# A change to a kernel

A Trainium2 kernel in raw Bass. Each change is traced through the code before it is run; then its result is given, and at the end why.

## The inputs

From the reference program:

~~~python
D_MODEL = 1024
BATCH = 1
SEQ = 1024
DEPTH = 1
DEC_BATCH = 8
DEC_SEQ = 8
PAST_LEN = 2048
PAGE_SIZE = 128
HEAD_DIM = 64
N_RWKV_HEADS = 8
RWKV_WIDTH = N_RWKV_HEADS * HEAD_DIM
N_Q_HEADS = 8
N_KV_HEADS = 2
GROUP = N_Q_HEADS // N_KV_HEADS
ATT_WIDTH = N_Q_HEADS * HEAD_DIM
KV_WIDTH = N_KV_HEADS * HEAD_DIM
MIX_WIDTH = RWKV_WIDTH + ATT_WIDTH
DECAY_LORA = 64
AAA_LORA = 64
GATE_LORA = 128
RWKV_COLS = 3 * RWKV_WIDTH + DECAY_LORA + AAA_LORA + GATE_LORA
IN_COLS = RWKV_COLS + ATT_WIDTH + 2 * KV_WIDTH
RWKV_SPLITS = (RWKV_WIDTH, 2 * RWKV_WIDTH, 3 * RWKV_WIDTH,
               3 * RWKV_WIDTH + DECAY_LORA, 3 * RWKV_WIDTH + DECAY_LORA + AAA_LORA)
WINDOW = 128
ROPE_THETA = 500000.0
ROPE_DIM = HEAD_DIM // 4
D_FF = 2816
N_ADA = 9
NORM_EPS = 1e-5
LNX_EPS = 64e-5
NEG_INF = -1e30
kernel_name = 'hymba_rwkv7_swa_sink_macaron_adaln_step'
~~~

The reference program's inputs, by name, type and shape:

~~~text
x_prompt: float32 [1, 1024, 1024]
x_sample: float32 [8, 8, 1024]
c_prompt: float32 [1, 1024]
c_sample: float32 [8, 1024]
state_wkv: float32 [1, 8, 8, 64, 64]
state_shift: float32 [1, 8, 1792]
cache_k: float32 [1, 8, 128, 2, 64]
cache_v: float32 [1, 8, 128, 2, 64]
w_ada: float32 [1, 1024, 9216]
b_ada: float32 [1, 9216]
norm_ffn1: float32 [1, 1024]
ffn1_w_gu: float32 [1, 1024, 5632]
ffn1_w_down: float32 [1, 2816, 1024]
norm_mix: float32 [1, 1024]
w_in: float32 [1, 1024, 2560]
mu_shift: float32 [1, 1792]
rwkv_w0: float32 [1, 512]
rwkv_w2: float32 [1, 64, 512]
rwkv_a0: float32 [1, 512]
rwkv_a2: float32 [1, 64, 512]
rwkv_g2: float32 [1, 128, 512]
rwkv_k_k: float32 [1, 512]
rwkv_k_a: float32 [1, 512]
rwkv_r_k: float32 [1, 8, 64]
ln_x_w: float32 [1, 512]
ln_x_b: float32 [1, 512]
attn_sinks: float32 [1, 8]
w_out: float32 [1, 1024, 1024]
norm_ffn2: float32 [1, 1024]
ffn2_w_gu: float32 [1, 1024, 5632]
ffn2_w_down: float32 [1, 2816, 1024]
norm_final: float32 [1024]
~~~

## The kernel

This version passes the check below. Parts that the changes do not touch are left out, as marked.

~~~python
from contextlib import ExitStack
import numpy as np
import concourse.bass as bass
from concourse import mybir
F32 = mybir.dt.float32
F32R = mybir.dt.float32r
ALU = mybir.AluOpType
ACT = mybir.ActivationFunctionType
AX = mybir.AxisListType
P = 128
D = 1024
KD = D // P
NP_TOK = 1024
NSEQ = 8
TSEQ = 8
NS_TOK = NSEQ * TSEQ
T = NP_TOK + NS_TOK
# ... lines 18 to 21 left out
PAIRS = RW // P
U_COLS = 1792
UC = U_COLS // P
WINDOW = 128
# ... lines 26 to 35 left out
    at, out = 0, {}
# ... lines 37 to 43 left out
KB = 1024
TB = T * 4
CONST_AT = BASE
X_AT = BASE + 17 * KB
HH_AT = X_AT + KD * TB
HL_AT = HH_AT + KD * TB
WT_AT = HL_AT + KD * TB
# ... lines 51 to 55 left out
TW_U = 384
KEPT_AT = WT_AT + 60 * KB + 25088
def up32(n):
    return (n + 31) // 32 * 32
# ... lines 60 to 70 left out
    before, upto = lo[:, None] < lc[None, :], lo[:, None] <= lc[None, :]
# ... lines 72 to 95 left out
def scan_keep():
    keep = np.ones((P, T), np.float32)
# ... lines 98 to 106 left out
        for part in range(2):
# ... lines 108 to 117 left out
class Core:
    def __init__(self, nc, dram, ctx):
        self.nc, self.dram, self.ctx = nc, dram, ctx
        self.phase_sems = []
        self.psum = [ctx.enter_context(nc.psum_tensor(f"bank{i}", [P, 512], F32)) for i in range(8)]
# ... lines 123 to 139 left out
        self.u = self.at("u", U_AT, [P, UC, T])
        self.shift_rows = self.at("shift_rows", KEPT_AT, [P, P])
        self.last_rows = self.at("last_rows", KEPT_AT + 512, [P, P])
        self.prev = self.at("prev", KEPT_AT + 1024, [P, NSEQ * UC])
        self.last = self.at("last", KEPT_AT + 1536, [P, 9, UC])
# ... lines 145 to 153 stand in the diff
        return self.nc.alloc_sbuf_tensor_at(name, shape, dt, offset=off)
    def c(self, name):
        a, n = CONST_COL[name]
        return self.const[:, a:a + n]
    def sem(self, name):
        sem = self.nc.alloc_semaphore(name)
        self.phase_sems.append(sem)
        return sem
    def release(self, keep=()):
        self.nc.clear_and_free_semaphores([s for s in self.phase_sems if s not in keep])
        self.nc.all_engine_barrier()
        self.phase_sems = list(keep)
# ... lines 166 to 175 left out
def load_and_modulate(k):
# ... lines 177 to 192 left out
        k.sem(n) for n in ("ada_used", "ada_mm", "ada_rows", "ada_turned", "ada_free"))
    mods_done = k.sem("mods_done")
    w_ada_view = d["w_ada"][0].rearrange("(q k p) (i n) -> q p i k n", p=P, k=2, n=D)
    with k.nc.Block() as block:
# ... lines 197 to 216 left out
        def _(pool):
            xv = d["x_prompt"][0].rearrange("(i j p) n -> j p i n", p=P, j=2)
            for j in range(2):
                pool.dma_start(x_in[j][:], xv[j][:, 0]).then_inc(x_in_done[j], 16)
            with pool.Fori(1, NP_TOK // P // 2) as i:
                for j in range(2):
                    pool.wait_ge(xt_mm, 2 * i + j - 1)
                    pool.dma_start(x_in[j][:], xv[j][:, bass.ds(i, 1)].rearrange("p o n -> p (o n)")
                                   ).then_inc(x_in_done[j], 16)
            pool.wait_ge(xt_mm, NP_TOK // P - 1)
            pool.dma_start(x_in[0][0:NS_TOK, :], d["x_sample"].rearrange("s t n -> (s t) n")).then_inc(x_in_done[0], 16)
# ... lines 228 to 244 left out
        def _(pe):
            ident = k.c("ident")
# ... lines 247 to 311 left out
class Norm:
# ... lines 313 to 322 left out
        (self.sq_done, self.sq_used, self.root_done, self.t_done, self.hi_done, self.lo_done) = (
            k.sem(f"{name}_{n}") for n in ("sq_done", "sq_used", "root_done", "t_done", "hi_done", "lo_done"))
# ... lines 325 to 341 left out
    def act_heads(self, act, t):
        a, n = self.spans(t)
        for c in range(KD):
            act.wait_ge(self.t_done, KD * t + c + 1)
            act.activation(self.k.hh[:, c, a:a + n], self.t[c % 4][:, 0:n], ACT.Identity,
                           bias=self.k.mod(self.i_shift, c)).then_inc(self.hi_done, 1)
# ... lines 348 to 412 left out
        ins = pe.matmul(out, wl, rh, start=False, stop=(n == last))
# ... lines 414 to 422 left out
    ins = dve.scalar_tensor_tensor(x[:, a:a + np_], bank[:, 0:np_], gate[:, 0:1], x[:, a:a + np_], ALU.mult, ALU.add)
    if np_ < n:
        ins = dve.tensor_tensor(per_seq(scratch), per_seq(bank[:, np_:n]), over_tokens(gate[:, 1:9]), ALU.mult)
# ... lines 426 to 515 left out
        def _(act):
            act.sem_inc(gate_free, 2)
            norm.act(act)
            norm.wait_all(act)
            with act.Fori(0, NGRP) as g:
                for u in range(NU):
                    n = TILES[u % NT][1]
                    act.wait_ge(gate_mm, NU * g + u + 1)
                    act.wait_ge(up_free, NU * g + u + 1)
                    act.activation(silu[u % 2][:, 0:n], k.psum[2 * (u % 2)][:, 0:n], ACT.Silu).then_inc(gate_free, 1)
# ... lines 526 to 576 left out
def stream_product(k, name, at, sections, rhs_hi, rhs_lo, split):
# ... lines 578 to 583 left out
    def run(eng, body, after_first=None):
        base = 0
# ... lines 586 to 590 left out
    with k.nc.Block() as block:
        @block.sync
        def _(sp):
            def body(g, i, load, evac):
                for j in range(2):
                    sp.wait_ge(lo_done, 2 * g + j + 1)
                    load(sp, raw[j], i, j, raw_in[j])
            run(sp, body)
        @block.gpsimd
        def _(pool):
            pool.sem_inc(lo_done, 2)
            def body(g, i, load, evac):
                for j in range(2):
                    pool.wait_ge(hi_done, 2 * g + j + 1)
                    pool.tensor_tensor(lo[j][:], raw[j][:], hi[j][:].bitcast(F32), ALU.subtract).then_inc(lo_done, 1)
            run(pool, body, lambda: split.pool(pool))
# ... lines 607 to 621 left out
        def _(act):
            def body(g, i, load, evac):
                for j in range(2):
                    act.wait_ge(raw_in[j], 16 * dmas * (g + 1))
                    act.wait_ge(mm_done, 6 * g + 3 * j + 3)
                    act.copy(hi[j][:], raw[j][:]).then_inc(hi_done, 1)
            run(act, body, lambda: split.restore_x(act))
        @block.vector
        def _(dve):
            dve.sem_inc(bank_free, 6)
            split.dve(dve)
            dve.wait_ge(split.x_back, 16)
            def body(g, i, load, evac):
                for j in range(2):
                    for t in range(NT):
                        dve.wait_ge(mm_done, 6 * g + 3 * j + t + 7)
                        evac(dve, i, j, t, k.psum[3 * j + t]).then_inc(bank_free, 1)
            run(dve, body)
QKV_AT = X_AT
R1_AT = X_AT + 6 * TB
U_AT = WT_AT
R2_AT = U_AT + 60 * KB
# ... lines 644 to 650 stand in the diff
    wu = w[:, 0:U_COLS].rearrange("(k p) (f n) -> p f k n", p=P, n=P)
    wq = w[:, U_COLS:U_COLS + RW].rearrange("(k p) (h c n) -> p c k h n", p=P, h=2, n=HD)
    wkv = w[:, U_COLS + RW:].rearrange("(k p) (f n) -> p f k n", p=P, n=P)
    norm = Norm(k, "mix", 3, U_AT, 0)
# ... lines 655 to 657 left out
    sq = [k.at(f"kk_sq{j}", X_AT + 6 * TB + TB * j, [P, T]) for j in range(2)]
    cos, sin = k.at("cos", X_AT + 6 * TB, [P, T]), k.at("sin", X_AT + 7 * TB, [P, T])
# ... lines 660 to 665 stand in the diff
    q_free, u_free, evac_done, z_done = (k.sem(f"w_in_{n}") for n in ("q_free", "u_free", "evac_done", "z_done"))
    shift_in, prev_mm, prev_done, last_mm, last_done = (
        k.sem(f"sh_{n}") for n in ("shift_in", "prev_mm", "prev_done", "last_mm", "last_done"))
    sq_done, ss_mm, ss_done, root_done = (k.sem(f"kk_{n}") for n in ("sq_done", "ss_mm", "ss_done", "root_done"))
# ... lines 670 to 679 stand in the diff
    def at(n, t):
        return 2 * t + n + 1 if n < 2 else NT * n + t + 1
    def bank(n, t):
        return k.psum[3 + t] if n == 1 else k.psum[t]
    def slot(n, t):
        return NT * (n - N_QKV) + t
# ... lines 686 to 692 stand in the diff
            def load(n):
                f, j = WIN_ORDER[n], n % 2
# ... lines 695 to 707 left out
            sp.wait_ge(norm.lo_done, NT)
            sp.wait_ge(spilled, 16)
# ... lines 710 to 715 stand in the diff
                if c >= 2:
                    sp.wait_ge(roped, c - 1)
                for r in (0, HD):
                    for half in (0, 8):
                        sp.dma_start(rot[c % 2][r + half:r + half + 8, :], k.qkv[r + 8 - half:r + 16 - half, c, :]
                                     ).then_inc(rot_in[c % 2], 16)
            exchange(0)
            for n in range(4, NC):
# ... lines 724 to 726 left out
                if n == 8:
                    for src, dst in (("cache_k", "sample_k"), ("cache_v", "sample_v")):
                        sp.dma_start(d[dst][0, :, 0:WINDOW - TSEQ].rearrange("s w h n -> s (w h n)"),
                                     d[src][0, :, TSEQ:WINDOW].rearrange("s w h n -> s (w h n)")).then_inc(k.cache_out, 16)
                    sp.wait_ge(rows_done, 1)
                    sp.dma_start(d["prompt_k"][0, 0].rearrange("w h n -> w (h n)"), k.k_rows[:]).then_inc(k.cache_out, 16)
# ... lines 733 to 738 stand in the diff
            sp.dma_start(d["sample_shift"][0].rearrange("s (c p) -> (s c) p", p=P), k.last_rows[UC:UC + NR, :]
                         ).then_inc(k.shift_out, 16)
        @block.gpsimd
        def _(pool):
            pool.dma_start(d["x_spill"], k.x[:]).then_inc(spilled, 16)
            for j in range(2):
                pool.memset(rot[j][:], 0.0).then_inc(zeroed, 1)
            for n in range(NC):
# ... lines 747 to 752 stand in the diff
                j, (a, width) = n % 2, TILES[t]
                if 2 <= n <= N_QKV:
                    pe.wait_ge(q_free, at(n - 1 if n > 2 else 0, t))
                elif n > N_QKV:
# ... lines 757 to 760 left out
            def key_sums(m):
                pe.wait_ge(sq_done, m + 1)
                sums_to_rows(k, pe, bank_t[0], m, sq[m % 2]).then_inc(ss_mm, 1)
            def values_and_sinks():
                pe.wait_ge(q_free, NT * N_QKV)
                for g in range(2):
                    for i in range(4):
# ... lines 768 to 799 stand in the diff
                b, cp = ATT_UNITS[u]
                pe.wait_ge(t_done, 2 * u + 2)
                if u:
# ... lines 803 to 808 stand in the diff
                        ins = pe.matmul(bank_o[r, 0:2 * WINDOW], v_tok[:, b - 1 + w, r], probT[:, w, h],
                                        start=(w == ws[0]), stop=(w == 1))
                ins.then_inc(o_mm, 1)
# ... lines 812 to 828 stand in the diff
            for t in range(NT):
# ... lines 830 to 841 left out
            pe.wait_ge(o_done, NA)
            pe.transpose(k.psum[7][0:9 * UC, 0:P], k.last[:].rearrange("p s c -> p (s c)"), k.c("ident")).then_inc(last_mm, 1)
        @block.scalar
        def _(act):
            def evac(n, t):
# ... lines 847 to 849 left out
                if f >= UC:
# ... lines 851 to 853 left out
                    else:
                        act.copy(dst, src[:, 0:width]).then_inc(q_free, 1)
# ... lines 856 to 861 stand in the diff
                if t < 2:
                    ins = act.copy(k.edge[:, f, t:t + 1], src[:, width - 1:width])
                else:
                    act.copy(k.last[:, 0, f:f + 1], src[:, TAIL - 1:TAIL])
                    ins = act.copy(k.last[:, 1:9, f], src[:, TAIL + TSEQ - 1:width:TSEQ])
                ins.then_inc(evac_done, 1)
            def key_square(m):
                if m >= 2:
                    act.wait_ge(ss_mm, m - 1)
                act.activation(sq[m % 2][:], k.u[:, 4 + m, :], ACT.Square, scale=k.p2("rwkv_k_k", m)).then_inc(sq_done, 1)
            def values_and_sinks():
# ... lines 873 to 882 stand in the diff
                act.activation(k.es[j], k.es[j], ACT.Exp)
                for i in range(4):
                    p = prob[j][:, i // 2, i % 2, keys(b)]
                    ins = act.activation(p, p, ACT.Exp, bias=k.neg_mx[j][:, i:i + 1], accum_out=k.sums[j][:, i:i + 1])
                ins.then_inc(exp_done, 1)
            def copy_turned(u):
                b = ATT_UNITS[u][0]
                act.wait_ge(t_mm, u + 1)
# ... lines 891 to 923 stand in the diff
            norm.wait_all(act)
# ... lines 925 to 935 left out
            act.copy(k.last_rows[0:9 * UC, :], k.psum[7][0:9 * UC, 0:P]).then_inc(last_done, 1)
        @block.vector
        def _(dve):
# ... lines 939 to 944 left out
            def add_previous(n, t):
                f, (a, width) = WIN_ORDER[n], TILES[t]
                z, src, mu = k.u[:, f], bank(n, t), k.p2("mu_shift", f)
                dve.wait_ge(evac_done, NT * (n - N_QKV) + t + 1)
# ... lines 949 to 956 left out
                if t == 2:
# ... lines 958 to 960 left out
                    dve.scalar_tensor_tensor(z[:, NP_TOK:T:TSEQ], k.prev[:, f:NR:UC], mu, z[:, NP_TOK:T:TSEQ],
                                             ALU.mult, ALU.add).then_inc(z_done, 1)
# ... lines 963 to 968 left out
            def rope(c):
# ... lines 970 to 973 left out
                dve.tensor_tensor(k.qkv[:, c], k.qkv[:, c], cos[:], ALU.mult)
                dve.drain()
# ... lines 976 to 982 stand in the diff
                if u >= 2:
# ... lines 984 to 991 stand in the diff
                dve.tensor_scalar(k.neg_mx[j], k.mx[j], -1.0, None, ALU.mult).then_inc(max_done, 1)
            def normalised(u):
                b, j = ATT_UNITS[u][0], u % 2
                dve.wait_ge(exp_done, u + 1)
                dve.tensor_tensor(k.sums[j], k.sums[j], k.es[j], ALU.add)
                dve.drain()
                dve.reciprocal(k.sums[j], k.sums[j])
                dve.drain()
# ... lines 1000 to 1002 left out
                ins.then_inc(norm_done, 1)
# ... lines 1004 to 1012 left out
            dve.drain().then_inc(prev_done, 1)
            for n in range(NC):
                if n >= N_QKV:
# ... lines 1016 to 1168 stand in the diff
    for t, (a, n) in enumerate(UTILES):
        ins = pe.matmul(bank[32 * t:32 * t + 8, 0:n], k.c("to_rows")[:, 8 * m:8 * m + 8], sq[:, a:a + n],
# ... lines 1171 to 1177 left out
        ins = row_to_heads(k, pe, banks[t], m, t, rows)
    return ins
def rwkv_keys(k):
# ... lines 1181 to 1187 left out
    keep = k.at("keep", o, [P, T]); o += TB
# ... lines 1189 to 1195 left out
    kf_done, sum_done, exp_done, bonus_in, bonus_mm, bonus_done, a_done, scaled = (
        k.sem(f"pr_{n}") for n in ("kf_done", "sum_done", "exp_done", "bonus_in", "bonus_mm", "bonus_done", "a_done",
# ... lines 1198 to 1207 left out
    with k.nc.Block() as block:
        @block.sync
        def _(sp):
# ... lines 1211 to 1216 stand in the diff
                t, m = UNITS[i]
                a, n = UTILES[t]
# ... lines 1219 to 1246 left out
        def _(act):
            def rates(i):
                t, m = UNITS[i]
                act.wait_ge(lora_mm, i + 1)
                for h, (dst, bias) in enumerate(((k.dec, "rwkv_w0"), (k.bb, "rwkv_a0"))):
                    act.activation(cut(dst, m, t), k.psum[2 * (i % 2) + h][:, 0:UTILES[t][1]], ACT.Sigmoid,
                                   bias=k.p2(bias, m)).then_inc(lora_used, 1)
            def key_factor(i):
                t, m = UNITS[i]
                act.wait_ge(lora_used, 2 * i + 2)
                act.activation(cut(k.bon, m, t), cut(k.bb, m, t), ACT.Identity, scale=k.p2("rwkv_k_a", m),
                               bias=k.one_ka[:, m:m + 1]).then_inc(kf_done, 1)
# ... lines 1259 to 1339 left out
        def _(pool):
            for i, (t, m) in enumerate(UNITS):
                n = UTILES[t][1]
                b, kz, rz = cut(k.bb, m, t), cut(k.u, 4 + m, t), cut(k.u, m, t)
                pool.wait_ge(bonus_in, i + 1)
                pool.wait_ge(exp_done, i + 1)
                pool.tensor_tensor(b, b, inv[i % 2][:, 0:n], ALU.mult)
                pool.tensor_tensor(kz, kz, inv[i % 2][:, 0:n], ALU.mult)
                pool.tensor_tensor(rz, rz, prd[i % 2][:, 0:n], ALU.mult).then_inc(scaled, 1)
# ... lines 1349 to 1373 left out
def gather(act, st, views):
    a, r, b, _, _ = views
    act.copy(st.ar[:, :, 0:HD], a)
    act.copy(st.ar[:, :, HD:P], r)
    for dst, src in ((st.a_bd, a), (st.b_bd, b)):
        for h in range(2):
            rows = slice(HD * h, HD * h + HD)
            ins = act.copy(dst[rows, :, HD * h:HD * h + HD], src[rows])
    return ins
def gather_kv(pool, st, views):
    for dst, src in ((st.k_bd, views[3]), (st.x, views[4])):
        for h in range(2):
            rows = slice(HD * h, HD * h + HD)
            ins = pool.tensor_copy(dst[rows, :, HD * h:HD * h + HD], src[rows])
    ins.then_inc(st.kv_in, 1)
def head_blocks(act, dst, src):
    for h in range(2):
        rows = slice(HD * h, HD * h + HD)
        ins = act.copy(dst[rows, :, HD * h:HD * h + HD], src[rows])
# ... lines 1393 to 1426 left out
        ins = four(st.bank[0], st.x, st.tt)
# ... lines 1428 to 1443 left out
        dve.tensor_tensor(st.t[:], st.t[:], over_pairs(k.c("ident")), ALU.add)
        dve.drain()
        dve.tensor_tensor(st.tt[:], st.tt[:], over_pairs(k.c("ident")), ALU.add).then_inc(st.dve, 1)
# ... lines 1447 to 1453 left out
        ins = dve.tensor_tensor(st.tt[:], st.tt[:], pair4(st.bank[0][:]), ALU.add)
# ... lines 1455 to 1474 left out
HALVES = (slice(0, HD), slice(HD, P))
# ... lines 1476 to 1522 left out
    bank_w, bank_u, bank_o, bank_s = k.psum[4:8]
# ... lines 1524 to 1538 left out
        def _(pool):
            pool.memset(state[:], 0.0).then_inc(state_zero, 1)
            st = k.streams[0]
            for t in (st.a_bd, st.b_bd, st.k_bd, st.x, st.lt, st.lak):
                pool.memset(t[:], 0.0).then_inc(zeroed, 1)
# ... lines 1544 to 1647 left out
                dve.tensor_tensor(st.t[:], st.t[:], folded("ident"), ALU.add)
                dve.tensor_copy(cs.k_tok[:], half(st.bank[0], 1))
                dve.drain()
                dve.tensor_tensor(cs.tt[:], cs.tt[:], folded("ident"), ALU.add).then_inc(st.dve, 1)
# ... lines 1652 to 1722 left out
        def _(sp):
            sp.wait_ge(wkv_rows, 1)
            sp.dma_start(k.dram["prompt_wkv"][0, 0].rearrange("g i j -> i g j"), wkv_rows_t[0:HD]).then_inc(wkv_out, 16)
            sp.wait_ge(wkv_out, 16)
# ... lines 1727 to 1732 left out
    rows = k.at("s_rows", o, [P, NSEQ, P]); o += 4096
# ... lines 1734 to 1738 left out
    zeroed, rows_in, sq_mm, sq_done, a_done, w_mm, w_done, u_mm, u_done, o_mm, o_done, up_mm, up_done, back_mm, back_done, out_sem = (
        k.sem(f"ss_{n}") for n in ("zeroed", "rows_in", "sq_mm", "sq_done", "a_done", "w_mm", "w_done", "u_mm", "u_done",
                                   "o_mm", "o_done", "up_mm", "up_done", "back_mm", "back_done", "out"))
# ... lines 1742 to 1750 left out
        def _(sp):
            sp.wait_ge(zeroed, 2)
            for m in range(PAIRS):
                if m >= 1:
                    sp.wait_ge(sq_mm, m)
                for h in range(2):
                    sp.dma_start(rows[HD * h:HD * h + HD, :, HD * h:HD * h + HD], state_v[m, h]).then_inc(rows_in, 16)
                if m >= 2:
                    store(sp, m - 2)
            store(sp, PAIRS - 2)
            store(sp, PAIRS - 1)
            sp.wait_ge(out_sem, 32 * PAIRS)
        @block.gpsimd
        def _(pool):
            for t in (rows, a_seq):
                pool.memset(t[:], 0.0).then_inc(zeroed, 1)
            pool.drain()
            gather_kv(pool, st, sample_views(k))
# ... lines 1769 to 1880 left out
    rows = k.at("gn_rows", R2_AT + 2 * TB, [P, TW_U])
# ... lines 1882 to 1889 left out
        def _(sp):
            sp.dma_start(g2[:], k.dram["rwkv_g2"][0]).then_inc(g2_in, 16)
# ... lines 1892 to 1953 left out
        def _(act):
            for m in range(PAIRS):
                act.wait_ge(dev_done, m + 1)
                if m >= 2:
                    act.wait_ge(var_mm, m - 1)
                act.activation(sq[m % 2][:], o(m), ACT.Square).then_inc(sq_done, 1)
            act.wait_ge(var_done, 1)
            act.activation(rows[0:72, :], rows[0:72, :], ACT.Sqrt).then_inc(root_done, 1)
            for m in range(PAIRS):
                act.wait_ge(scaled, m + 1)
                act.activation(o(m), o(m), ACT.Identity, scale=k.p2("ln_x_w", m), bias=k.p2("ln_x_b", m)
                               ).then_inc(affine_done, 1)
        @block.gpsimd
        def _(pool):
            for m in range(PAIRS):
                pool.wait_ge(affine_done, m + 1)
                pool.tensor_tensor(o(m), o(m), k.bon[:, m], ALU.add).then_inc(bonus_done, 1)
# ... lines 1971 to 2020 left out
def store_output(k):
    x_now = [k.at(f"x_now{j}", WT_AT + 4096 * j, [P, KD, P]) for j in range(2)]
    rows = [k.at(f"y_rows{j}", WT_AT + 4096 * (2 + j), [P, D]) for j in range(2)]
    squares = k.at("y_squares", WT_AT + 4096 * 4, [P, D])
    weight = k.at("y_weight", WT_AT + 4096 * 5, [P, D])
    sums = [k.at(f"y_sums{j}", WT_AT + 4096 * 6 + 32 * j, [P, 4]) for j in range(2)]
    weight_in, now_done, turned, sq_done, sum_done, root_done, rows_done = (
# ... lines 2028 to 2038 left out
    with k.nc.Block() as block:
        @block.vector
        def _(dve):
# ... lines 2042 to 2045 left out
            def tile(i, j, n, n_next):
# ... lines 2047 to 2049 left out
                dve.tensor_tensor(sums[j][0:n, 2:3], sums[j][0:n, 0:1], sums[j][0:n, 1:2], ALU.add).then_inc(sum_done, 1)
                dve.wait_ge(root_done, 2 * i + j + 1)
                dve.reciprocal(sums[j][0:n, 3:4], sums[j][0:n, 3:4])
                dve.drain()
# ... lines 2054 to 2058 left out
                ins.then_inc(rows_done, 1)
            dve.sem_inc(rows_done, 2)
# ... lines 2061 to 2064 left out
        def _(pe):
            def tile(i, j, n, n_next):
                pe.wait_ge(now_done, 2 * i + j + 1)
                pe.wait_ge(rows_done, 2 * i + j + 1)
                for c in range(KD):
                    ins = pe.transpose(k.psum[2 * j + c // 4][0:n, P * (c % 4):P * (c % 4) + P], x_now[j][:, c, 0:n],
                                       k.c("ident"))
                ins.then_inc(turned, 1)
            pe.sem_inc(turned, 2)
            tiles(pe, tile)
        @block.scalar
        def _(act):
            def tile(i, j, n, n_next):
                act.wait_ge(turned, 2 * i + j + 3)
                for h in range(2):
                    ins = act.activation(squares[0:n, 512 * h:512 * h + 512], k.psum[2 * j + h][0:n, :], ACT.Square,
                                         accum_out=sums[j][0:n, h:h + 1])
# ... lines 2082 to 2085 left out
                act.drain()
            tiles(act, tile)
        @block.sync
        def _(sp):
# ... lines 2090 to 2093 left out
            with sp.Fori(0, NTT // 2) as i:
                for j in range(2):
                    sp.wait_ge(rows_done, 2 * i + j + 3)
                    sp.dma_start(yv[j][:, bass.ds(i, 1)].rearrange("p o n -> p (o n)"), rows[j][:]).then_inc(y_out[j], 16)
            sp.wait_ge(rows_done, NTT + 3)
# ... lines 2099 to 2105 stand in the diff
        ("sample_k", [1, NSEQ, WINDOW, 2, HD]), ("sample_v", [1, NSEQ, WINDOW, 2, HD])]
def build(nc, dram):
    with ExitStack() as ctx:
        k = Core(nc, dram, ctx)
# ... lines 2110 to 2117 stand in the diff
        rwkv_finish(k)
        output_projection(k)
        k.release(keep=(k.cache_out,))
        ffn(k, "f2", dram["ffn2_w_gu"], dram["ffn2_w_down"], 6)
        store_output(k)
def kernel(**inputs):
# ... lines 2124 to 2128 left out
    arrays, dram = {}, {}
    for name, value in given.items():
        a = np.ascontiguousarray(value)
        arrays[f"in_{name}"] = a
        dram[name] = nc.dram_tensor(f"in_{name}", a.shape, mybir.dt.from_np(a.dtype), kind="ExternalInput").ap()
    for name, shape in OUTS:
        dram[name] = nc.dram_tensor(f"out_{name}", shape, F32, kind="ExternalOutput").ap()
    dram["x_spill"] = nc.dram_tensor("x_spill", [P, KD, T], F32, kind="Internal").ap()
# ... lines 2137 to 2139 left out
~~~

## The check

Each version is built for the chip and then run in the instruction-level simulator with its race detector on. The run must end, and the outputs must be finite and agree with the reference within bounds. A version can fail by a data race, a semaphore race, a deadlock, NaN or inf, wrong values, a read of memory that it has not written, or a refusal by the build. The simulator fills memory that was never written with NaN and refuses most reads of bytes that still belong to an earlier tile.

## Change 1, to the kernel above

~~~diff
--- before.py
+++ after.py
@@ -145,9 +145,10 @@
         self.edge = self.at("edge", KEPT_AT + 2048, [P, UC, 2])
         self.kk_rows = self.at("kk_rows", KEPT_AT + 2176, [P, TW_U])
         self.k_rows = self.at("k_rows", KEPT_AT + 3712, [P, P])
-        small = self.at("att_small", KEPT_AT + 4224, [P, 48])
+        small = self.at("att_small", KEPT_AT + 4224, [P, 56])
         self.mx, self.neg_mx, self.sums, self.es = ([small[:, 16 * j + 4 * i:16 * j + 4 * i + 4] for j in range(2)] for i in range(4))
         self.sink_p, self.sink_row = small[:, 32:40], small[0:1, 40:48]
+        self.sink_s, self.sink4 = small[:, 48:52], small[0:4, 52:54]
         self.qkv = self.at("qkv", QKV_AT, [P, 6, T])
     def at(self, name, off, shape, dt=F32):
         assert off % 4 == 0 and off + 4 * int(np.prod(shape[1:])) <= END, name
@@ -644,7 +645,10 @@
 WIN_ORDER = [14, 15, 16, 17, 18, 19, 12, 13, 4, 5, 6, 7, 0, 1, 2, 3, 8, 9, 10, 11]
 N_QKV = 6
 ATT_UNITS = [(b, cp) for b in range(NP_TOK // WINDOW) for cp in range(2)]
+SAMPLE = 6
+ATT_UNITS.insert(SAMPLE, (None, None))
 NA = len(ATT_UNITS)
+NK = WINDOW + TSEQ
 def input_projection(k):
     d = k.dram
     w = d["w_in"][0]
@@ -660,6 +664,9 @@
     prob = [k.at(f"prob{j}", X_AT + 6 * TB + 4096 * j, [P, 2, 2, 2 * WINDOW]) for j in range(2)]
     rot = [k.at(f"rot{j}", U_AT + (8 + j) * TB, [P, T]) for j in range(2)]
     probT = k.at("probT", U_AT + 10 * TB, [P, 2, 2, 2 * WINDOW])
+    kc, k_old, v_cache, v_new = (k.at(n, U_AT + j * TB, [P, NSEQ, P]) for j, n in enumerate(("kc", "k_old", "v_cache", "v_new")))
+    q_new = k.at("q_new", U_AT + 9 * TB, [P, NSEQ, 4 * TSEQ])
+    k_new = k.at("k_new", U_AT + 9 * TB + 1024, [P, P])
     v_tok = k.at("v_tok", U_AT + 11 * TB, [P, NP_TOK // WINDOW, P])
     raw_in = [k.sem(f"w_in_raw_in{j}") for j in range(2)]
     hi_done, lo_done, mm_done, spilled = (k.sem(f"w_in_{n}") for n in ("hi_done", "lo_done", "mm_done", "spilled"))
@@ -670,10 +677,13 @@
     k.shift_out, k.cache_out = k.sem("shift_out"), k.sem("cache_out")
     zeroed, tab_in, roped, sink_in, v_mm, v_done, rows_done, v_out = (
         k.sem(f"att_{n}") for n in ("zeroed", "tab_in", "roped", "sink_in", "v_mm", "v_done", "rows_done", "v_out"))
+    cache_in, old_mm, old_done, new_mm, new_done, q_done, new_out = (
+        k.sem(f"ats_{n}") for n in ("cache_in", "old_mm", "old_done", "new_mm", "new_done", "q_done", "new_out"))
     rot_in = [k.sem(f"rot_in{j}") for j in range(2)]
     s_mm, max_done, exp_done, norm_done, t_mm, t_done, o_mm, o_done = (
         k.sem(f"att_{n}") for n in ("s_mm", "max_done", "exp_done", "norm_done", "t_mm", "t_done", "o_mm", "o_done"))
     bank_s, bank_t, bank_o = k.psum[3:5], k.psum[5:7], k.psum[7]
+    LAST = 2 * NA + 2
     NC = len(WIN_ORDER)
     NR = NSEQ * UC
     TAIL = NP_TOK - TILES[2][0]
@@ -686,7 +696,18 @@
     def windows(b):
         return (1,) if b == 0 else (0, 1)
     def keys(b):
-        return slice(WINDOW if b == 0 else 0, 2 * WINDOW)
+        return slice(WINDOW if b == 0 else 0, NK if b is None else 2 * WINDOW)
+    def score_part(u, i):
+        b, cp = ATT_UNITS[u]
+        base = NK * i if b is None else 2 * WINDOW * i
+        return slice(base + keys(b).start, base + keys(b).stop)
+    def new(s):
+        return slice(NP_TOK + TSEQ * s, NP_TOK + TSEQ * s + TSEQ)
+    def rows(s):
+        return slice(32 * (s % 4), 32 * (s % 4) + 32)
+    def sinks(u):
+        cp = ATT_UNITS[u][1]
+        return k.sink_s if cp is None else k.sink_p[:, 4 * cp:4 * cp + 4]
     with k.nc.Block() as block:
         @block.sync
         def _(sp):
@@ -710,6 +731,10 @@
             sp.dma_start(cos[:], d["cos"]).then_inc(tab_in, 16)
             sp.dma_start(sin[:], d["sin"]).then_inc(tab_in, 16)
             sp.dma_start(k.sink_row, d["attn_sinks"]).then_inc(sink_in, 16)
+            for h in range(2):
+                sp.dma_start(k.sink4[:, h:h + 1], d["attn_sinks"][:, 4 * h:4 * h + 4].rearrange("o c -> c o")).then_inc(sink_in, 16)
+            sp.dma_start(kc[:], d["cache_k"][0].rearrange("s w h n -> w s (h n)")).then_inc(cache_in, 16)
+            sp.dma_start(v_cache[:], d["cache_v"][0].rearrange("s w h n -> w s (h n)")).then_inc(cache_in, 16)
             sp.wait_ge(zeroed, 2)
             def exchange(c):
                 sp.wait_ge(q_free, at(c, NT - 1))
@@ -733,6 +758,12 @@
                     sp.wait_ge(v_done, 2)
                     sp.dma_start(d["prompt_v"][0, 0].rearrange("w h n -> w (h n)"), v_tok[:, NP_TOK // WINDOW - 1]
                                  ).then_inc(v_out, 16)
+                    for s in range(NSEQ):
+                        sp.dma_start(d["sample_k"][0, s, WINDOW - TSEQ:WINDOW].rearrange("w h n -> w (h n)"),
+                                     k_new[TSEQ * s:TSEQ * s + TSEQ]).then_inc(new_out, 16)
+                    sp.wait_ge(new_done, 2)
+                    sp.dma_start(d["sample_v"][0, :, WINDOW - TSEQ:WINDOW].rearrange("s w h n -> w s (h n)"), v_new[0:TSEQ]
+                                 ).then_inc(new_out, 16)
             sp.wait_ge(last_done, 1)
             sp.dma_start(d["prompt_shift"][0].rearrange("o (c p) -> (o c) p", p=P), k.last_rows[0:UC, :]
                          ).then_inc(k.shift_out, 16)
@@ -747,6 +778,10 @@
                 j = n % 2
                 pool.wait_ge(hi_done, n + 1)
                 pool.tensor_tensor(lo[j][:], raw[j][:], hi[j][:].bitcast(F32), ALU.subtract).then_inc(lo_done, 1)
+                if n == N_QKV + 2:
+                    pool.wait_ge(roped, 5)
+                    pool.tensor_copy(q_new[:].rearrange("p s (c t) -> p s c t", t=TSEQ),
+                                     k.qkv[:, 0:4, NP_TOK:T].rearrange("p c (s t) -> p s c t", t=TSEQ)).then_inc(q_done, 1)
         @block.tensor
         def _(pe):
             def product(n, t):
@@ -768,32 +803,59 @@
                         ins = pe.transpose(bank_t[g][:, P * i:P * i + P],
                                            k.qkv[:, 5, P * (4 * g + i):P * (4 * g + i) + P], k.c("ident"))
                     ins.then_inc(v_mm, 1)
+                pe.wait_ge(cache_in, 32)
+                for g in range(2):
+                    for i in range(4):
+                        ins = pe.transpose(bank_s[g][:, P * i:P * i + P], kc[:, 4 * g + i], k.c("ident"))
+                    ins.then_inc(old_mm, 1)
                 pe.wait_ge(roped, 5)
-                pe.wait_ge(sink_in, 16)
+                pe.wait_ge(sink_in, 48)
                 pe.wait_ge(prev_done, 1)
                 pe.transpose(bank_o[:, 0:P], k.qkv[:, 4, NP_TOK - P:NP_TOK], k.c("ident"))
-                pe.matmul(bank_o[:, 256:264], k.c("ones")[0:1, :], k.sink_row, start=True, stop=True).then_inc(v_mm, 1)
+                pe.transpose(bank_o[0:NS_TOK, P:2 * P], k.qkv[:, 4, NP_TOK:T], k.c("ident"))
+                pe.matmul(bank_o[:, 256:264], k.c("ones")[0:1, :], k.sink_row, start=True, stop=True)
+                pe.matmul(bank_o[:, 264:266], k.c("row_chunk")[0:4, :], k.sink4, start=True, stop=True).then_inc(v_mm, 1)
+            def new_values():
+                pe.wait_ge(v_done, 2)
+                for g in range(2):
+                    for i in range(4):
+                        ins = pe.transpose(bank_t[g][0:TSEQ, P * i:P * i + P], k.qkv[:, 5, new(4 * g + i)], k.c("ident"))
+                    ins.then_inc(new_mm, 1)
             def scores(u):
                 b, cp = ATT_UNITS[u]
                 if u >= 1:
                     pe.wait_ge(max_done, u)
+                else:
+                    pe.wait_ge(old_done, 2)
+                if b is None:
+                    pe.wait_ge(q_done, 1)
+                    for s in range(NSEQ):
+                        for h, r in enumerate(HALVES):
+                            out = bank_s[h][rows(s), NK * (s // 4):NK * (s // 4) + NK]
+                            pe.matmul(out[:, 0:WINDOW], q_new[r, s], k_old[r, s], start=True, stop=True)
+                            ins = pe.matmul(out[:, WINDOW:NK], q_new[r, s], k.qkv[r, 4, new(s)], start=True, stop=True)
+                    ins.then_inc(s_mm, 1)
+                    return
                 now = slice(WINDOW * b, WINDOW * b + WINDOW)
                 seen = slice(WINDOW * b - (WINDOW if b else 0), WINDOW * b + WINDOW)
                 for i in range(2):
                     for h, r in enumerate(HALVES):
-                        at_ = 2 * WINDOW * i + keys(b).start
-                        ins = pe.matmul(bank_s[h][:, at_:2 * WINDOW * (i + 1)], k.qkv[r, 2 * cp + i, now],
+                        ins = pe.matmul(bank_s[h][:, score_part(u, i)], k.qkv[r, 2 * cp + i, now],
                                         k.qkv[r, 4, seen], start=True, stop=True)
                 ins.then_inc(s_mm, 1)
             def turn_probs(u):
                 b, cp = ATT_UNITS[u]
                 pe.wait_ge(norm_done, u + 1)
-                pe.wait_ge(t_done, 2 * u) if u else pe.wait_ge(v_done, 2)
+                if u:
+                    pe.wait_ge(t_done, 2 * u)
+                else:
+                    pe.wait_ge(new_done, 2)
                 for w in windows(b):
+                    part = slice(WINDOW * w, min(WINDOW * w + WINDOW, keys(b).stop))
                     for h in range(2):
                         for i in range(2):
                             at_ = P * (2 * h + i)
-                            ins = pe.transpose(bank_t[w][:, at_:at_ + P], prob[u % 2][:, i, h, WINDOW * w:WINDOW * w + WINDOW],
+                            ins = pe.transpose(bank_t[w][0:part.stop - part.start, at_:at_ + P], prob[u % 2][:, i, h, part],
                                                k.c("ident"))
                 ins.then_inc(t_mm, 1)
             def weighted(u):
@@ -803,6 +865,14 @@
                     pe.wait_ge(o_done, u)
                 else:
                     pe.wait_ge(rows_done, 1)
+                if b is None:
+                    for s in range(NSEQ):
+                        for h, r in enumerate(HALVES):
+                            out, seen = bank_o[r, 32 * s:32 * s + 32], slice(P * (s // 4) + 32 * (s % 4), P * (s // 4) + 32 * (s % 4) + 32)
+                            pe.matmul(out, v_cache[:, s, r], probT[:, 0, h, seen], start=True, stop=False)
+                            ins = pe.matmul(out, v_new[0:TSEQ, s, r], probT[0:TSEQ, 1, h, seen], start=False, stop=True)
+                    ins.then_inc(o_mm, 1)
+                    return
                 ws = windows(b)
                 for w in ws:
                     for h, r in enumerate(HALVES):
@@ -812,17 +882,19 @@
             def attention(s):
                 if s == 0:
                     values_and_sinks()
-                u = s // 2
-                if s % 2 == 0:
+                if s == 1:
+                    new_values()
+                u = (s - 1) // 2
+                if s % 2 == 1:
                     if 1 <= u <= NA:
                         turn_probs(u - 1)
                     if u < NA:
                         scores(u)
                 elif 1 <= u <= NA:
                     weighted(u - 1)
-                m = s - 2 * NA - 3
-                if 0 <= m < PAIRS:
-                    key_sums(m)
+                if s in (LAST + 1, LAST + 2):
+                    for m in range(2):
+                        key_sums(2 * (s - LAST - 1) + m)
             norm.pe(pe)
             pe.wait_ge(shift_in, 16)
             pe.transpose(k.psum[7][:, 0:NR], k.shift_rows[0:NR, :], k.c("ident")[0:NR, 0:NR]).then_inc(prev_mm, 1)
@@ -856,6 +928,8 @@
                     return
                 if f == 10 and t == 0:
                     act.wait_ge(o_mm, NA)
+                if f == 3 and t == 0:
+                    act.wait_ge(new_out, 16 * (NSEQ + 1))
                 if f == 11 and t == 0:
                     act.wait_ge(v_out, 16)
                 act.activation(k.u[:, f, a:a + width], src[:, 0:width], ACT.Identity, scale=k.one_mu[:, f:f + 1])
@@ -873,10 +947,21 @@
                 for g in range(2):
                     act.wait_ge(v_mm, g + 1)
                     act.copy(v_tok[:, 4 * g:4 * g + 4].rearrange("p b n -> p (b n)"), bank_t[g][:]).then_inc(v_done, 1)
+                for g in range(2):
+                    act.wait_ge(old_mm, g + 1)
+                    act.copy(k_old[:, 4 * g:4 * g + 4].rearrange("p b n -> p (b n)"), bank_s[g][:]).then_inc(old_done, 1)
                 act.wait_ge(v_mm, 3)
+                for g in range(2):
+                    act.copy(k.sink_s[:, 2 * g:2 * g + 2], bank_o[:, 264:266])
+                act.copy(k_new[0:NS_TOK], bank_o[0:NS_TOK, P:2 * P])
                 act.copy(k.sink_p.rearrange("p (c h) -> p c h", h=2),
                          bank_o[:, 256:264].rearrange("p (h c) -> p c h", h=2))
                 act.copy(k.k_rows[:], bank_o[:, 0:P]).then_inc(rows_done, 1)
+            def new_values():
+                for g in range(2):
+                    act.wait_ge(new_mm, g + 1)
+                    act.copy(v_new[0:TSEQ, 4 * g:4 * g + 4].rearrange("p s n -> p (s n)"), bank_t[g][0:TSEQ, :]
+                             ).then_inc(new_done, 1)
             def exps(u):
                 b, j = ATT_UNITS[u][0], u % 2
                 act.wait_ge(max_done, u + 1)
@@ -891,33 +976,40 @@
                 if b == 0:
                     act.sem_inc(t_done, 1)
                 for w in windows(b):
-                    act.copy(probT[:, w].rearrange("p h n -> p (h n)"), bank_t[w][:]).then_inc(t_done, 1)
+                    r = slice(0, TSEQ if b is None and w else P)
+                    act.copy(probT[r, w].rearrange("p h n -> p (h n)"), bank_t[w][r, :]).then_inc(t_done, 1)
             def take_out(u):
                 b, cp = ATT_UNITS[u]
                 act.wait_ge(o_mm, u + 1)
+                if b is None:
+                    act.copy(k.qkv[:, 0:4, NP_TOK:T].rearrange("p c (s t) -> p c s t", t=TSEQ),
+                             bank_o[:, 0:32 * NSEQ].rearrange("p (s c t) -> p c s t", s=NSEQ, c=4)).then_inc(o_done, 1)
+                    return
                 act.copy(k.qkv[:, 2 * cp:2 * cp + 2, WINDOW * b:WINDOW * b + WINDOW],
                          bank_o[:, 0:2 * WINDOW].rearrange("p (c q) -> p c q", c=2)).then_inc(o_done, 1)
             def attention(s):
                 if s == 0:
                     values_and_sinks()
-                u = s // 2
-                if s % 2 == 0:
+                if s == 1:
+                    new_values()
+                u = (s - 1) // 2
+                if s % 2 == 1:
                     if 1 <= u <= NA:
                         copy_turned(u - 1)
                     if u < NA:
                         exps(u)
                 elif 1 <= u <= NA:
                     take_out(u - 1)
-                if s == 7:
+                if s == 8:
                     act.wait_ge(z_done, 1)
                     act.activation(k.u[0:HD, 12, :], k.u[0:HD, 12, :], ACT.Tanh)
-                if s == 2 * NA + 2:
+                if s == LAST:
                     act.wait_ge(z_done, PAIRS + 2)
                     act.activation(k.u[:, 13, :], k.u[:, 13, :], ACT.Sigmoid)
-                m = s - 2 * NA - 2
-                if 0 <= m < PAIRS:
-                    key_square(m)
-                if m == PAIRS + 2:
+                if s in (LAST, LAST + 1):
+                    for m in range(2):
+                        key_square(2 * (s - LAST) + m)
+                if s == LAST + 3:
                     act.wait_ge(ss_done, 1)
                     act.activation(k.kk_rows[0:72, :], k.kk_rows[0:72, :], ACT.Sqrt).then_inc(root_done, 1)
             norm.act(act)
@@ -976,7 +1068,7 @@
                 dve.tensor_tensor(k.qkv[:, c], k.qkv[:, c], rot[c % 2][:], ALU.add).then_inc(roped, 1)
             def masked(u):
                 (b, cp), j = ATT_UNITS[u], u % 2
-                sink = k.sink_p[:, 4 * cp:4 * cp + 4]
+                sink, mask = sinks(u), k.c("mask_s" if b is None else "mask_p")
                 dve.wait_ge(s_mm, u + 1)
                 if u == 0:
                     dve.wait_ge(rows_done, 1)
@@ -984,8 +1076,7 @@
                     dve.wait_ge(t_mm, u - 1)
                 for i in range(4):
                     c, h = i // 2, i % 2
-                    part = slice(2 * WINDOW * c + keys(b).start, 2 * WINDOW * (c + 1))
-                    dve.tensor_tensor_reduce(prob[j][:, c, h, keys(b)], bank_s[h][:, part], k.c("mask_p")[:, keys(b)], 1.0,
+                    dve.tensor_tensor_reduce(prob[j][:, c, h, keys(b)], bank_s[h][:, score_part(u, c)], mask[:, keys(b)], 1.0,
                                              sink[:, i:i + 1], ALU.add, ALU.max, k.mx[j][:, i:i + 1])
                 dve.drain()
                 dve.tensor_tensor(k.es[j], sink, k.mx[j], ALU.subtract)
@@ -1016,153 +1107,18 @@
                     for t in range(NT):
                         s = slot(n, t)
                         add_previous(n, t)
-                        if s % 2 == 0 and s // 2 < NA:
+                        if s % 2 == 1 and s // 2 < NA:
                             masked(s // 2)
                             normalised(s // 2)
-                        if s == 2 * NA + 7:
+                        if s == LAST + 3:
                             key_norms()
-                        if s == 2 * NA + 8:
+                        if s == LAST + 4:
                             dve.wait_ge(root_done, 1)
                             dve.reciprocal(k.kk_rows[0:72, :], k.kk_rows[0:72, :])
                 if n + 2 < NC:
                     head(n + 2)
                 if 1 <= n <= 5:
                     rope(n - 1)
-def attention_sample(k):
-    d = k.dram
-    NK = WINDOW + TSEQ
-    o = R1_AT
-    kc = k.at("kc", o, [P, NSEQ, P]); o += 4096
-    v_cache = k.at("v_cache", o, [P, NSEQ, P]); o += 4096
-    k_old = k.at("k_old", o, [P, NSEQ, P]); o += 4096
-    v_new = k.at("v_new", o, [P, NSEQ, P]); o += 4096
-    prob = k.at("prob_s", o, [P, 2, 2, NK]); o += up32(16 * NK)
-    old_T = k.at("old_T", o, [P, 4, P]); o += 2048
-    new_T = k.at("new_T", o, [P, 4, P]); o += 2048
-    q_new = k.at("q_new", o, [P, NSEQ, 4 * TSEQ]); o += 1024
-    k_new = k.at("k_new", o, [P, P]); o += 512
-    sink4 = k.at("sink4", o, [4, 2]); o += 32
-    small = k.at("ats_small", o, [P, 24]); o += 96
-    mx, neg_mx, sums, es, sink = (small[:, 4 * i:4 * i + 4] for i in range(5))
-    sink_in, k_in, v_in, new_mm, new_done, rows_done, old_mm, old_done = (
-        k.sem(f"ats_{n}") for n in ("sink_in", "k_in", "v_in", "new_mm", "new_done", "rows_done", "old_mm", "old_done"))
-    s_mm, max_done, exp_done, norm_done, t_mm, t_done, o_mm, o_done = (
-        k.sem(f"ats_{n}") for n in ("s_mm", "max_done", "exp_done", "norm_done", "t_mm", "t_done", "o_mm", "o_done"))
-    q_done = k.sem("ats_q_done")
-    ident = k.c("ident")
-    def new(s):
-        return slice(NP_TOK + TSEQ * s, NP_TOK + TSEQ * s + TSEQ)
-    def rows(s):
-        return slice(32 * (s % 4), 32 * (s % 4) + 32)
-    with k.nc.Block() as block:
-        @block.sync
-        def _(sp):
-            for h in range(2):
-                sp.dma_start(sink4[:, h:h + 1], d["attn_sinks"][:, 4 * h:4 * h + 4].rearrange("o c -> c o")).then_inc(sink_in, 16)
-            sp.dma_start(kc[:], d["cache_k"][0].rearrange("s w h n -> w s (h n)")).then_inc(k_in, 16)
-            sp.dma_start(v_cache[:], d["cache_v"][0].rearrange("s w h n -> w s (h n)")).then_inc(v_in, 16)
-            sp.wait_ge(rows_done, 1)
-            for s in range(NSEQ):
-                sp.dma_start(d["sample_k"][0, s, WINDOW - TSEQ:WINDOW].rearrange("w h n -> w (h n)"),
-                             k_new[TSEQ * s:TSEQ * s + TSEQ]).then_inc(k.cache_out, 16)
-            sp.wait_ge(new_done, 2)
-            sp.dma_start(d["sample_v"][0, :, WINDOW - TSEQ:WINDOW].rearrange("s w h n -> w s (h n)"), v_new[0:TSEQ]
-                         ).then_inc(k.cache_out, 16)
-            k.n_cache_out = 3 + NSEQ + 1
-            sp.wait_ge(k.shift_out, 32)
-            sp.wait_ge(k.cache_out, 16 * k.n_cache_out)
-        @block.tensor
-        def _(pe):
-            for g in range(2):
-                for i in range(4):
-                    ins = pe.transpose(k.psum[6 + g][0:TSEQ, P * i:P * i + P], k.qkv[:, 5, new(4 * g + i)], ident)
-                ins.then_inc(new_mm, 1)
-            pe.transpose(k.psum[2][0:NS_TOK, 0:P], k.qkv[:, 4, NP_TOK:T], ident)
-            pe.wait_ge(sink_in, 32)
-            pe.matmul(k.psum[2][:, P:P + 2], k.c("row_chunk")[0:4, :], sink4[:], start=True, stop=True).then_inc(new_mm, 1)
-            pe.wait_ge(k_in, 16)
-            for g in range(2):
-                for i in range(4):
-                    ins = pe.transpose(k.psum[g][:, P * i:P * i + P], kc[:, 4 * g + i], ident)
-                ins.then_inc(old_mm, 1)
-            pe.wait_ge(rows_done, 1)
-            pe.wait_ge(q_done, 1)
-            for g in range(2):
-                pe.wait_ge(old_done, g + 1)
-                for s in range(4 * g, 4 * g + 4):
-                    for h, r in enumerate(HALVES):
-                        out = k.psum[2 + 2 * g + h][rows(s)]
-                        q = q_new[r, s]
-                        pe.matmul(out[:, 0:WINDOW], q, k_old[r, s], start=True, stop=True)
-                        ins = pe.matmul(out[:, WINDOW:NK], q, k.qkv[r, 4, new(s)], start=True, stop=True)
-                ins.then_inc(s_mm, 1)
-            pe.wait_ge(norm_done, 1)
-            for i in range(4):
-                p = prob[:, i // 2, i % 2]
-                pe.transpose(k.psum[0][:, P * i:P * i + P], p[:, 0:WINDOW], ident)
-                ins = pe.transpose(k.psum[1][0:TSEQ, P * i:P * i + P], p[:, WINDOW:NK], ident)
-            ins.then_inc(t_mm, 1)
-            pe.wait_ge(v_in, 16)
-            pe.wait_ge(new_done, 2)
-            pe.wait_ge(t_done, 2)
-            for s in range(NSEQ):
-                for h, r in enumerate(HALVES):
-                    i, out = 2 * (s // 4) + h, k.psum[6][r, 32 * s:32 * s + 32]
-                    pe.matmul(out, v_cache[:, s, r], old_T[:, i, rows(s)], start=True, stop=False)
-                    ins = pe.matmul(out, v_new[0:TSEQ, s, r], new_T[0:TSEQ, i, rows(s)], start=False, stop=True)
-            ins.then_inc(o_mm, 1)
-        @block.gpsimd
-        def _(pool):
-            pool.tensor_copy(q_new[:].rearrange("p s (c t) -> p s c t", t=TSEQ),
-                             k.qkv[:, 0:4, NP_TOK:T].rearrange("p c (s t) -> p s c t", t=TSEQ)).then_inc(q_done, 1)
-        @block.scalar
-        def _(act):
-            for g in range(2):
-                act.wait_ge(new_mm, g + 1)
-                act.copy(v_new[0:TSEQ, 4 * g:4 * g + 4].rearrange("p s n -> p (s n)"), k.psum[6 + g][0:TSEQ, :]
-                         ).then_inc(new_done, 1)
-            act.wait_ge(new_mm, 3)
-            act.copy(sink[:, 0:2], k.psum[2][:, P:P + 2])
-            act.copy(sink[:, 2:4], k.psum[2][:, P:P + 2])
-            act.copy(k_new[0:NS_TOK], k.psum[2][0:NS_TOK, 0:P]).then_inc(rows_done, 1)
-            act.wait_ge(old_mm, 1)
-            act.copy(k_old[:, 0:4].rearrange("p s n -> p (s n)"), k.psum[0][:]).then_inc(old_done, 1)
-            act.wait_ge(max_done, 1)
-            act.activation(es, es, ACT.Exp)
-            for i in range(4):
-                p = prob[:, i // 2, i % 2]
-                ins = act.activation(p, p, ACT.Exp, bias=neg_mx[:, i:i + 1], accum_out=sums[:, i:i + 1])
-            ins.then_inc(exp_done, 1)
-            act.wait_ge(t_mm, 1)
-            act.copy(old_T[:].rearrange("p c n -> p (c n)"), k.psum[0][:]).then_inc(t_done, 1)
-            act.wait_ge(o_mm, 1)
-            act.copy(k.qkv[:, 0:4, NP_TOK:T].rearrange("p c (s t) -> p c s t", t=TSEQ),
-                     k.psum[6][:, 0:32 * NSEQ].rearrange("p (s c t) -> p c s t", s=NSEQ, c=4)).then_inc(o_done, 1)
-        @block.vector
-        def _(dve):
-            dve.wait_ge(old_mm, 2)
-            dve.wait_ge(old_done, 1)
-            dve.tensor_copy(k_old[:, 4:8].rearrange("p s n -> p (s n)"), k.psum[1][:]).then_inc(old_done, 1)
-            dve.wait_ge(rows_done, 1)
-            for i in range(4):
-                dve.wait_ge(s_mm, i // 2 + 1)
-                dve.tensor_tensor_reduce(prob[:, i // 2, i % 2], k.psum[2 + i][:, 0:NK], k.c("mask_s"), 1.0,
-                                         sink[:, i:i + 1], ALU.add, ALU.max, mx[:, i:i + 1])
-            dve.drain()
-            dve.tensor_tensor(es, sink, mx, ALU.subtract)
-            dve.tensor_scalar(neg_mx, mx, -1.0, None, ALU.mult).then_inc(max_done, 1)
-            dve.wait_ge(exp_done, 1)
-            dve.tensor_tensor(sums, sums, es, ALU.add)
-            dve.drain()
-            dve.reciprocal(sums, sums)
-            dve.drain()
-            for i in range(4):
-                p = prob[:, i // 2, i % 2]
-                ins = dve.tensor_scalar(p, p, sums[:, i:i + 1], None, ALU.mult)
-            ins.then_inc(norm_done, 1)
-            dve.wait_ge(t_mm, 1)
-            dve.tensor_copy(new_T[0:TSEQ].rearrange("p c n -> p (c n)"), k.psum[1][0:TSEQ, :]).then_inc(t_done, 1)
-            dve.wait_ge(o_done, 1)
 UNITS = [(t, m) for t in range(len(UTILES)) for m in range(PAIRS)]
 NU = len(UNITS)
 def sums_to_rows(k, pe, bank, m, sq):
@@ -1211,6 +1167,7 @@
             sp.dma_start(w2a2[0:HD, :], d["rwkv_w2"][0]).then_inc(lora_in, 16)
             sp.dma_start(w2a2[HD:P, :], d["rwkv_a2"][0]).then_inc(lora_in, 16)
             sp.dma_start(keep[:], d["scan_keep"]).then_inc(keep_in, 16)
+            sp.wait_ge(k.shift_out, 32)
         @block.tensor
         def _(pe):
             def lora(i):
@@ -2099,7 +2056,7 @@
             sp.dma_start(k.dram["y_sample"].rearrange("s t n -> (s t) n"), rows[0][0:NS_TOK, :]).then_inc(y_out[0], 16)
             sp.wait_ge(y_out[0], 16 * (NTT // 2 + 2))
             sp.wait_ge(y_out[1], 16 * (NTT // 2 + 1))
-            sp.wait_ge(k.cache_out, 16 * k.n_cache_out)
+            sp.wait_ge(k.cache_out, 16 * 3)
 OUTS = [("y_prompt", [1, NP_TOK, D]), ("y_sample", [NSEQ, TSEQ, D]), ("prompt_wkv", [1, 1, 8, HD, HD]),
         ("prompt_shift", [1, 1, U_COLS]), ("prompt_k", [1, 1, WINDOW, 2, HD]), ("prompt_v", [1, 1, WINDOW, 2, HD]),
         ("sample_wkv", [1, NSEQ, 8, HD, HD]), ("sample_shift", [1, NSEQ, U_COLS]),
@@ -2110,8 +2067,7 @@
         load_and_modulate(k)
         ffn(k, "f1", dram["ffn1_w_gu"], dram["ffn1_w_down"], 0)
         input_projection(k)
-        attention_sample(k)
-        k.release(keep=(k.cache_out,))
+        k.release(keep=(k.cache_out, k.shift_out))
         rwkv_keys(k)
         rwkv_prompt(k)
         rwkv_sample(k)
~~~

### Trace

1. Hunks in order.
 - `Core`: `small` grows from 48 to 56 columns; `sink_s` takes 48:52 and `sink4` takes 52:54.
 - Module level: a `(None, None)` unit goes in at index 6, so NA is 17; `NK` is 136.
 - `input_projection`, memory: `kc`, `k_old`, `v_cache`, `v_new` lie over u slots 0 to 3; `q_new` and `k_new` over slot 9. Seven new semaphores; `LAST` is 36.
 - Helpers: `keys`, `score_part`, `new`, `rows`, `sinks`.
 - sync: sink and cache loads, new-row stores on `new_out`.
 - gpsimd: the `q_new` copy at n = 8.
 - tensor, scalar, vector: cache and new-value transposes, the sample unit in banks 3 to 7, attention moved one slot later.
 - `attention_sample` is removed; `shift_out` is waited for in `rwkv_keys`; the final `cache_out` wait is 48.

2. Space. `KEPT_AT` is BASE + 17408 + 104448 + 61440 + 25088 = BASE + 208384. `small` ends at +4448, so BASE + 212832, up from 212800. BASE and END are left out. The growth is 32 bytes, and 212832 is within about 208 KiB counted from BASE. No overrun can be shown.

3. Do the cache loads land on live bytes? Norm "mix" has its scratch at U_AT, where `kc` begins. The loads follow `sp.wait_ge(norm.lo_done, NT)`. The `cos` load already overwrites x chunk 6 after that wait, so the count must mean that all three tiles are finished, and the low parts are the last use of the scratch. `cache_in` gets 32 from two DMAs and PE waits for 32, so the full sum covers both. `sink_in` gets three increments, and PE waits for 48. These close.

4. Slot calendar. WIN_ORDER puts f = 12, 13, 4..7, 0..3, 8..11 at n = 6..19, so slot 3(n-6) writes u[0] at 18, u[1] at 21, u[2] at 24, u[3] at 27, u[8] at 30, u[9] at 33, u[10] at 36, u[11] at 39. Score unit u runs at slot 2u+1, its turn at 2u+3, its weighted sum at 2u+4. The sample unit u = 6 has slots 13, 15 and 16. `kc` is read at slot 0, `k_old` and `q_new` at 13, `v_cache` and `v_new` at 16. Each evacuation follows a later PE product, and matmuls complete in program order, so all PE reads end first. The store sources `k_new` and `v_new` are protected by `act.wait_ge(new_out, 16 * (NSEQ + 1))`, 144, at f = 3; eight plus one DMAs supply exactly 144. `k_new` goes only at slot 33, after that wait. Closed.

5. Does `q_new` collide with `rot1`, which has the same address? `rot1` serves c = 1 and 3. Pool waits for `roped` 5 before writing, and DVE has passed rope(3) by then. `k_new` is written after `v_mm` 3, for which PE waited `roped` 5. `q_new` reads sample columns of qkv; take_out(6) rewrites them only after `o_mm` 7, behind `q_done`. Closed by `pool.wait_ge(roped, 5)`.

6. Startup banks. Transposes of `kc` go to banks 3 and 4, last used by product n = 1; `pe.wait_ge(q_free, NT * N_QKV)` covers that. scores(0) waits `old_done` 2. New values enter banks 5 and 6 after `v_done` 2, and turn_probs(0) waits `new_done` 2. Bank 7 gets columns 0:128, 128:256, 256:264 and 264:266; a later `start=True` clears bits and not data. ACT reads after `v_mm` 3, and weighted(0) waits `rows_done`. `rows_done` sits on the last ACT copy; the Trainium skill gives ScalarE strict FIFO, so the `sink_s` and `k_new` copies precede it.

7. Does sync block itself at n = 8 on `new_done` 2? That needs PE and ACT slot 1, which is n = 6, t = 1, whose weights were loaded earlier. Slot 0 needs `roped` 5, as the existing `rows_done` wait there does. Nothing needs load(9). The exchange schedule lines are left out, but that existing wait shows exchange(4) precedes n = 8. Pool waiting for `roped` 5 at n = 8 depends only on DVE work at n = 5. No cycle.

8. Sample unit. Scores: rows 32(s%4), columns 136(s//4) in bank 3+h, so all 128 rows and 272 columns are written. h = 0 and h = 1 use different row tiles but different banks, so the row-tile rule is kept. `masked` reads `score_part` = 136c..136c+136 against `mask_s`, with `sink_s` column 2c+h. Parts turned are 0:128 and 128:136; the second fills rows 0:8 of bank 6, and ACT copies only those rows. `seen` is 128(s//4) + 32(s%4), matching `P * (2 * h + i)` with i = s//4. The accumulating pair is adjacent, start then no start, on one region. take_out unpacks (s c t) as `q_new` packs it. Values agree.

9. Counters. Units with b = 0 add one extra `t_done`; the sample unit adds two by its copies, so 2u holds. At slot 35 turn_probs(16), at 36 weighted(16) waiting `t_done` 34 and `o_done` 16, both from ACT slots 35 and 34. ACT's evac at slot 36 waits `o_mm` 17; PE reaches it without needing that evac. Resolved.

10. Tail. key_square 0, 1 run at 36 and 2, 3 at 37; key_sums 0, 1 at 37 and 2, 3 at 38. key_square(2) waits `ss_mm` 1, fed by `sq_done` 1 from slot 36. key_norms stays at DVE slot 39; ACT now waits `ss_done` at 39 instead of 40. DVE's slot 39 needs evac 39, which ACT issues before attention, since exps already depended on that order. The reciprocal is at 40. `sq` over `prob` follows ACT's `t_mm` 17 wait. No hang.

11. Removed waits. `shift_out` survives release and is awaited at 32 in `rwkv_keys`. The old block also awaited all `cache_out`; now three DMAs, 48, are awaited only at the end. Could `prompt_k`'s read of `k_rows` (KEPT_AT+3712) meet a later write there? Printed later buffers stay off it: `store_output` ends near WT_AT+24.6 KiB, far below KEPT_AT at WT_AT+86528. The ffn and rwkv_prompt allocations are left out, as is anything over `last_rows` in `rwkv_keys`. Nothing printed overlaps, so this stays a residual risk.

12. Weighing. No printed line shows a fault. The riskiest new access is the reuse of u[3] and u[9] under outgoing DMAs, closed by the 144 wait on `new_out`. The remaining doubt is the dropped early `cache_out` wait, which could only become a data race through an unseen overlay. The forecast is a pass.

Verdict before the run: it passes the check (chance of passing: 75 in 100).

### Result

The version passed the check. It also gave the right result on a Trainium2 chip.

## Why change 1 passed

A near version failed with a semaphore race:

~~~text
SemaphoreRace: Pool (I-5462) clears semaphore 166:shift_out from 32 to 0 but is not ordered after these increments of it, which may then land after it:
  SP (I-2279) (incremented it to 16)
  SP (I-2280) (incremented it to 32)
~~~

From that version to this one:

~~~diff
--- before.py
+++ after.py
@@ -1168,4 +1168,5 @@
             sp.dma_start(w2a2[HD:P, :], d["rwkv_a2"][0]).then_inc(lora_in, 16)
             sp.dma_start(keep[:], d["scan_keep"]).then_inc(keep_in, 16)
+            sp.wait_ge(k.shift_out, 32)
         @block.tensor
         def _(pe):
@@ -2067,5 +2068,5 @@
         ffn(k, "f1", dram["ffn1_w_gu"], dram["ffn1_w_down"], 0)
         input_projection(k)
-        k.release(keep=(k.cache_out,))
+        k.release(keep=(k.cache_out, k.shift_out))
         rwkv_keys(k)
         rwkv_prompt(k)
~~~

The near version broke at `shift_out`. `input_projection` ends with SP stores to `prompt_shift` and `sample_shift`, each adding 16. The removed `attention_sample` held `sp.wait_ge(k.shift_out, 32)`, and the next release cleared the semaphore only after that wait.

With that block gone, the near version's `k.release(keep=(k.cache_out,))` still cleared `shift_out`, and nothing had waited for it. The message says so: Pool clears it from 32 to 0 without order after the SP increments to 16 and 32. I-2279 and I-2280 are likely those two stores. The later barrier in `release` does not help: it comes after the clear, and the Trainium skill's DMA page makes the full semaphore count the sign that a transfer has landed.

This version uses `k.release(keep=(k.cache_out, k.shift_out))`, so `release` filters the semaphore out of its clear and puts it back in `phase_sems`. SP then runs `sp.wait_ge(k.shift_out, 32)` in `rwkv_keys`. The later printed release that no longer keeps it is therefore ordered after both increments. The deciding rule, that a clear must be ordered after every earlier increment of its semaphore, comes from the message. `cache_out` stays in the printed releases until its final wait at 48, which its three DMAs supply.

The trace in hindsight. The forecast was right. Step 11 decided it: "`shift_out` survives release and is awaited at 32" names both lines that matter, though it does not say that the clear would otherwise race with the increments. Step 12 ranks the reuse of u[3] and u[9] as riskiest instead; the 144 there recounts as 16 times 9.

One number in step 11 is false: "ends near WT_AT+24.6 KiB". The last `y_sums` ends at 24576 + 32 + 16 = 24624 bytes, 24.05 KiB; the gap to 86528 stands.

Steps 3, 7, 9 and 10 lean on left-out Norm, load and evac lines. For the checked run, the result settles the open doubts about the space limit and an overlay of `k_rows` or `last_rows`.

To carry over. When a phase is merged away, list the semaphore waits in its removed block. For each one on a semaphore that SP's DMAs raise, check that the next release either comes after another wait for its full DMA count or keeps that semaphore until such a wait.
